# A change to a kernel

A Trainium2 kernel in raw Bass. Each change is traced through the code before it is run; then its result is given, and at the end why.

## The inputs

From the reference program:

~~~python
D_MODEL = 1024
BATCH = 1
SEQ = 512
DEPTH = 1
DEC_BATCH = 8
DEC_SEQ = 1
PAST_LEN = 2048
PAGE_SIZE = 128
HEAD_DIM = 64
D_MIX = D_MODEL
GROUP_W = D_MIX // 4
C_CONV = GROUP_W
H_NSA = GROUP_W // HEAD_DIM
H_MOBA = GROUP_W // HEAD_DIM
C_POOL = GROUP_W
CONV_W = 31
L_CMP = 32
CMP_STRIDE = 16
L_SEL = 64
N_SEL = 16
WINDOW = 512
MOBA_BLOCK = 256
MOBA_TOPK = 3
POOL_WINDOWS = (2, 4, 8, 16)
POOL_GROUPS = len(POOL_WINDOWS)
POOL_GW = C_POOL // POOL_GROUPS
POOL_MAX = max(POOL_WINDOWS)
D_FF = 4 * D_MODEL
ALPHA = (2 * DEPTH) ** 0.25
BETA = (8 * DEPTH) ** -0.25
LN_EPS = 1e-5
Q_CHUNK = 64
WIN_QBLOCK = 128
ATTN_SCALE = HEAD_DIM ** -0.5
N_CONV_IN = 2 * C_CONV
N_NSA_Q = H_NSA * HEAD_DIM
N_NSA_KV = 6 * HEAD_DIM
N_NSA_G = 3 * H_NSA
N_MOBA_IN = 3 * H_MOBA * HEAD_DIM
N_POOL_IN = C_POOL
N_IN = N_CONV_IN + N_NSA_Q + N_NSA_KV + N_NSA_G + N_MOBA_IN + N_POOL_IN
IN_SPLITS = tuple(int(s) for s in np.cumsum([N_CONV_IN, N_NSA_Q, N_NSA_KV, N_NSA_G, N_MOBA_IN]))
~~~

The reference program's inputs, by name, type and shape:

~~~text
x_prompt: float32 [1, 512, 1024]
x_sample: float32 [8, 1, 1024]
cache_moba_kv: float32 [1, 160, 128, 2, 4, 64]
cache_nsa_kv: float32 [1, 160, 128, 4, 64]
state_nsa_win: float32 [1, 8, 512, 2, 64]
state_conv: float32 [1, 8, 30, 256]
state_pool: float32 [1, 8, 15, 256]
page_table: int32 [8, 16]
w_in: float32 [1, 1024, 2188]
conv_dw: float32 [1, 31, 256]
conv_dw_b: float32 [1, 256]
conv_ln_g: float32 [1, 256]
conv_ln_b: float32 [1, 256]
conv_pw: float32 [1, 256, 256]
nsa_cmp_pos: float32 [1, 2, 32, 64]
nsa_cmp_w1: float32 [1, 2, 2048, 64]
nsa_cmp_w2: float32 [1, 2, 64, 64]
pool_w: float32 [1, 4, 64, 64]
pool_scale: float32 [1, 256]
w_out: float32 [1, 1024, 1024]
ln1_g: float32 [1, 1024]
ln1_b: float32 [1, 1024]
w_up: float32 [1, 1024, 4096]
w_down: float32 [1, 4096, 1024]
ln2_g: float32 [1, 1024]
ln2_b: float32 [1, 1024]
~~~

## The kernel

This version passes the check below. Parts that the changes do not touch are left out, as marked.

~~~python
import concourse.bass as bass
from concourse import mybir
from contextlib import ExitStack
import numpy as np
F32 = mybir.dt.float32
F32R = mybir.dt.float32r
BF16 = mybir.dt.bfloat16
I32 = mybir.dt.int32
ALU = mybir.AluOpType
ACT = mybir.ActivationFunctionType
AX = mybir.AxisListType
P = 128
D = 1024
KT = D // P
T, B = 512, 8
NT = T + B
HALF = NT // 2
NX = NT + 2
H, HD = 4, 64
PAGE, PAGES = 128, 16
NPOOL = 160
NCHUNK = 128
NCMP = NCHUNK - 1
NCMP_P = T // 16 - 1
NSELB = 33
CW = 31
ALPHA = 2.0 ** 0.25
EPS = 1e-5
NEG = -1e30
FF = 4 * D
NG = 4
QT = T // P
S_CMP, S_Q, S_KSEL, S_KWIN, S_V, S_GATE, S_CA, S_CG, S_PO, S_MQ, S_MK, S_MV = 0, 1, 3, 4, 5, 6, 7, 9, 11, 13, 15, 17
NSLOT = 19
PANEL_SLOT = [S_CA, S_CG, S_CMP, S_Q, S_Q + 1, S_CA + 1, S_CG + 1, S_PO, S_PO + 1, S_MQ, S_MQ + 1,
              S_KSEL, S_V, S_MK, S_MK + 1, S_MV, S_MV + 1]
NSA_PANEL = 5
N_IN_PANELS = len(PANEL_SLOT)
NGATE, GW = 12, 32
ROW_SLOTS = [(S_GATE, S_KSEL, S_V, S_KWIN), (S_Q, S_Q + 1, S_MQ, S_MQ + 1), (S_MK, S_MK + 1, S_MV, S_MV + 1)]
MIX_SLOT = [S_CA, S_CA + 1, S_Q, S_Q + 1, S_MQ, S_MQ + 1, S_PO, S_PO + 1]
MIX_ORDER = [0, 1, 6, 7, 2, 3, 4, 5]
OUT0 = N_IN_PANELS
FFN = []
# ... lines 45 to 47 left out
N_PANELS = FF0 + len(FFN)
NRAW, NW = 3, 2
NCONSTS = 7
C_ID, C_MASK, C_COVER, C_DELTA, C_HM, C_INVC, C_INVW, C_PICK, C_GSUM = 0, 128, 318, 351, 359, 363, 395, 397, 413
NCONST = 425
M_ID, M_CAUS, M_CMP = 0, 128, 256
V_DW, V_DWB, V_CG, V_CB, V_PS, V_G1, V_B1, V_G2, V_B2, V_POS, V_W2, V_PW, V_PO = (
    0, 62, 64, 66, 68, 70, 78, 86, 94, 102, 134, 198, 710)
NVEC = 966
ROWS = [r for _i in range(QT) for r in [("cmp", 0, _i)] + [(_k, _t, _i) for _k in ("sel", "win") for _t in range(2)]]
NR0 = len(ROWS)
ROWS += [("moba", _t, _i) for _i in reversed(range(QT)) for _t in range(2)]
NR = len(ROWS)
COLS = [c for _t in range(2) for c in [("cmp", _t, 0)] + [(_k, _t, _j) for _k in ("sel", "win") for _j in range(QT)]]
COLS += [("moba", _t, _j) for _t in range(2) for _j in range(QT)]
NC = len(COLS)
OUTS_OF = [("nsa", 0), ("nsa", 1), ("moba", 0), ("moba", 1)]
BRANCH = {"cmp": 0, "sel": 1, "win": 2, "moba": 3}
def out_of(n):
    kind, t, j = COLS[n]
    return OUTS_OF.index(("moba" if kind == "moba" else "nsa", t))
COL_FIRST = [n == 0 or out_of(n) != out_of(n - 1) for n in range(NC)]
COL_LAST = [n == NC - 1 or out_of(n) != out_of(n + 1) for n in range(NC)]
MU = B * 4
def col_banks(n):
    return (0, 3) if COLS[n][0] == "moba" and n % 2 else (4, 5)
ATT_PANEL = 13
ROW_PIECES = (4, 9, 9, 6)
MU1, UNIT = 16, 4.4
NCN = sum(c[0] != "moba" for c in COLS)
ALONE = 25
TAPS = [(k, 0) for k in range(ALONE)]
for _q in range(CW):
    TAPS += [(ALONE + _q, 0)] * (ALONE + _q < CW) + [(_q, 1)]
TAPS_BEHIND = {1: 4, 2: 3, 3: 6, 4: 6, 5: 6, 6: 11, 7: 10, 8: 8, 9: 8}
PIECES = 4
X_POOL = (4, 7)
def timeline():
    tl = [("load_x", 0), ("load_panel", 1), ("load_small", 0), ("load_panel", 2), ("load_w1", 0)]
    for k in range(KT):
        tl += [("xsplit", k)] + ([("split", 0, k // 2)] if k % 2 == 0 else [])
    def panel(i, mid=()):
        out = []
        ahead = 2 if i >= OUT0 else 1
        if i + ahead < N_PANELS and i + ahead != OUT0:
            out.append(("split", i + ahead))
        if i + NRAW + ahead - 1 < N_PANELS and (i >= OUT0 or i + NRAW < OUT0):
            out.append(("load_panel", i + NRAW + ahead - 1))
        out.append(("mm", i))
        out += list(mid)
        out.append(("evac", i))
        return out
    def spread(atoms, extras):
        out = []
        n = len(atoms)
        for q, s in enumerate(atoms):
            out.append(s)
            out += [e for e in extras[q * len(extras) // n:(q + 1) * len(extras) // n] if e]
        return out
    def pieces(i, first, n, extras):
        out = [s for s in panel(i) if s[0] not in ("mm", "evac")]
        atoms = [s for q in range(n) for s in (("mm", i, q, n), ("row", first + q))]
        if i == ATT_PANEL:
            rows_ = [s for s in atoms if s[0] == "row"]
            mms = [s for s in atoms if s[0] == "mm"]
            return out + mms[:2] + [("kv", B), ("csc", 0)] + mms[2:] + [("zcols", 0), ("evac", i)] + spread(rows_, extras)
        if i == N_IN_PANELS - 1:
            atoms = [s for q in range(n) for s in (("mm", i, q, n + 2), ("row", first + q))]
            return out + spread(atoms, extras) + [("lse", 0), ("lse", 1)] + [("mm", i, q, n + 2) for q in (n, n + 1)] + [("evac", i)]
        return out + spread(atoms[:-1] + [("evac", i), atoms[-1]], extras)
    def merged(*streams):
        steps = [s for stream in streams for s in stream]
        return [s for _, s in sorted(steps, key=lambda p: p[0])]
    taps = 0
    pending = []
    att = 0
    M = lambda lo, hi: [s for u in range(lo, hi) for s in (("mu", u), ("mp", u - 1))]
# ... lines 125 to 202 left out
    def tail(n, m):
        out = {1: [("xsum", n)]}.get(m, [])
        out = out + [("pre", n, k) for k in {2: (3, 4), 3: (5,), 4: (6, 7)}.get(m, ())]
        return out + [("xs", n, k) for k in {2: (0,), 3: (1, 2), 4: (3, 4), 5: (5,), 6: (6,), 7: (7,)}.get(m, ())]
# ... lines 207 to 221 left out
TL = timeline()
Y_POOL_SUB = (3, 4, 5, 6, 7)
Y_ORDER = range(KT)
ACC = []
# ... lines 226 to 234 left out
NACCF = ACC.index(("mm", FF0))
PAIR = [1 if NACC0 <= n < NACC1 else n % 2 if n < NACCF else (0, 1, 3)[(n - NACCF) % 3] for n in range(len(ACC))]
ACC_NO = {k: n for n, k in enumerate(ACC)}
def split_no(n):
    return PIECES + n
def reader(key):
    kind, n = key
    if kind == "mm":
        return int(n >= OUT0)
    return {"pool": 0, "gate": 0, "cmean": 1, "cvar": 0, "cpw": 0}[kind]
def nread(key):
    r = reader(key)
    return sum(reader(k) == r for k in ACC[:ACC_NO[key] + 1])
USES = [[], [], [], []]
# ... lines 249 to 260 left out
def nth(bank, step):
    return USES[bank].index(step)
def build(nc, a, o):
    ctx = ExitStack()
    with ctx:
        def sem(name):
            return ctx.enter_context(nc.semaphore(name))
        at = [16512]
        def place(name, shape, dt=F32, offset=None):
            size = 4
            for s in shape[1:]:
                size *= s
            if offset is None:
                offset = at[0]
                at[0] += (size + 31) // 32 * 32
            return nc.alloc_sbuf_tensor_at(name, shape, dt, offset=offset)
        o_xres = at[0]
        xres = place("xres", [P, KT, NT])
        o_op = at[0]
        opH = place("opH", [P, KT, NT], F32R)
        opL = place("opL", [P, KT, NT], F32R)
        o_raw = at[0]
        raw = place("raw", [P, NRAW, KT * P])
# ... lines 284 to 295 left out
        PT = place("PT", [P, 2, 2, T], F32, o_a + 16384)
# ... lines 297 to 299 left out
        WB = place("WB", [B, 13, P], F32, o_op + 2 * NT * 4)
# ... lines 301 to 311 left out
        def centred(eng, n, k):
            if k < 3:
                eng.wait_ge(ln_d, 3 * n + k + 1)
            else:
                read(eng, ("mm", (OUT0, N_PANELS - KT)[n] + k))
# ... lines 317 to 320 left out
        def wslot(i):
            return i % NW if i < OUT0 else (i - OUT0) % (NW + 1)
        def wtiles(two, third, i):
            return third[:, :, :] if wslot(i) == NW else two[:, wslot(i)]
        def wuser(i):
            return max([m for m in range(i) if wslot(m) == wslot(i)], default=None)
# ... lines 327 to 333 left out
        OM = place("OM", [P, MU, HD], F32, o_a)
# ... lines 335 to 349 left out
        QM = place("QM", [P, 2, B, 32])
# ... lines 351 to 399 left out
        psum = ctx.enter_context(nc.psum_tensor("psum", [P, 8, 512], F32))
        def acc(key):
            p = PAIR[ACC_NO[key]]
            return psum[:, 2 * p:2 * p + 2, :]
        def read(eng, key):
            eng.wait_ge(acc_read[reader(key)], nread(key))
        def bank_read(eng, k, step):
            eng.wait_ge(bfree[k], nth(k, step) + 1)
        raw_in = [sem(f"raw_in{i}") for i in range(NRAW)]
        xk_in = [sem(f"x_in{k}") for k in range(KT)]
        x_in, small_in, w1_in, ids_in = sem("x_in"), sem("small_in"), sem("w1_in"), sem("ids_in")
# ... lines 411 to 414 left out
        out_state, out_z, out_y, out_early, out_conv, out_rows = (
            sem("out_state"), sem("out_z"), sem("out_y"), sem("out_early"), sem("out_conv"), sem("out_rows"))
        xh_done, xl_done = sem("xh_done"), sem("xl_done")
        h_done, l_done, mm_done = sem("h_done"), sem("l_done"), sem("mm_done")
        acc_read = [sem("acc_read_by_scalar"), sem("acc_read_by_vector")]
        const_done = sem("const_done")
        vch, ach, pch, vtap, vln = sem("vector_chain"), sem("scalar_chain"), sem("gpsimd_chain"), sem("tap_done"), sem("ln_scaled")
        bias_in = sem("bias_in")
        xc_done, cmp_mm, cmp_t1, cmp_u, cmp_th, hid_done, kv_mm, kc_done = (
# ... lines 424 to 428 left out
            sem("zr_mm"), sem("zc_mm"), sem("vn_done"), sem("gate_t"), sem("gate_done"))
        qk_done, max_done, exp_done, sum_done, ln_done, x_done, xt_mm, xth_done, cq_done, cexp_done, pv_done, o_done, pick_done = (
            sem("qk_done"), sem("max_done"), sem("exp_done"), sem("sum_done"), sem("log_done"), sem("shift_done"), sem("shift_t"),
            sem("shift_h"), sem("cq_done"), sem("cexp_done"), sem("pv_done"), sem("o_done"), sem("pick_done"))
        pool_d, pool_mm = sem("pool_d"), sem("pool_mm")
        cm_mm, csq_done, cv_mm, cn_done, cth, cact, cpw_mm = (
            sem("cm_mm"), sem("csq_done"), sem("cv_mm"), sem("cn_done"), sem("cth"), sem("cact"), sem("cpw_mm"))
        bfree = [sem(f"bank_free{k}") for k in range(4)]
        csc_mm, csc_exp, csc_done, ctr_mm, ctr_done, cimp_mm = (
            sem("csc_mm"), sem("csc_exp"), sem("csc_done"), sem("ctr_mm"), sem("ctr_done"), sem("cimp_mm"))
        win_mm, win_exp, win_l = sem("win_mm"), sem("win_exp"), sem("win_l")
        ms_mm, mmax, mt_mm, mp_mm, om_done = (
            sem("ms_mm"), sem("mmax"), sem("mt_mm"), sem("mp_mm"), sem("om_done"))
        stat_mm, comb_sub, comb_exp, wb_done, back_mm = (
            sem("stat_mm"), sem("comb_sub"), sem("comb_exp"), sem("wb_done"), sem("back_mm"))
        pscaled, st_mm, spv_mm, md_done, mpv_mm, fin_o, fin_mm = (
            sem("pscaled"), sem("st_mm"), sem("spv_mm"), sem("md_done"), sem("mpv_mm"), sem("fin_o"), sem("fin_mm"))
        mixh, mixl = sem("mixh"), sem("mixl")
        gate_in, gate_mm = sem("gate_weights_in"), sem("gate_mm")
        ln_mm, ln_d, ln_sq, lnv_mm, ln_std, ln_n, ln_h, ln_l = (
            sem("ln_mm"), sem("ln_d"), sem("ln_sq"), sem("lnv_mm"), sem("ln_std"), sem("ln_n"), sem("ln_h"), sem("ln_l"))
        xsum_done, smean_mm, dsum_done, qsum_done, ln_dsq, ln_var, ln_r, ln_c, ln_e, ln_m, up_t, wcol_done, ln_pre = (
            sem("xsum_done"), sem("smean_mm"), sem("dsum_done"), sem("qsum_done"), sem("ln_dsq"), sem("ln_var"), sem("ln_r"),
            sem("ln_c"), sem("ln_e"), sem("ln_m"), sem("up_t"), sem("wcol_done"), sem("ln_pre"))
        relu_done, sq_done, hidh_done, hid_l_done = sem("relu_done"), sem("sq_done"), sem("hidh_done"), sem("hid_l_done")
        block = ctx.enter_context(nc.Block())
        @block.sync
        def _(sp_):
            def load_panel(i):
                if i >= NRAW:
                    sp_.wait_ge(l_done, split_no(i - NRAW))
                if OUT0 <= i < OUT0 + NRAW:
                    sp_.wait_ge(spv_mm, i - OUT0 + 1)
                dst = raw[:, i % NRAW, :]
                sp_.dma_start(dst, a["panels"][i]).then_inc(raw_in[i % NRAW], 16)
            def pages(first, n):
                return nc.values_load_multi_w_load_instructions(
                    page_ids[0:1, first:first + n], [mybir.EngineType.SP])[1]
            def load_unit(q):
                for p, v in enumerate(pages(q * 4, 4)):
                    sp_.dma_start(moba_ring[q % 4][:, p, :],
                                  a["moba_pages"][bass.ds(v, 1)].rearrange("a p n -> (a p) n")).then_inc(moba_in[q % 4], 16)
            for kind, n, *part in TL:
                if kind == "load_panel":
                    load_panel(n)
                elif kind == "load_x" and n == 0:
                    for k in range(KT):
                        sp_.dma_start(xres[:, k, :], a["xT"][:, k, :]).then_inc(xk_in[k], 16)
                        if k == 0:
                            sp_.dma_start(wgate[:, :], a["w_gate"]).then_inc(gate_in, 16)
                            load_panel(0)
                elif kind == "load_small":
                    sp_.dma_start(page_ids[:, :], a["page_table"]).then_inc(ids_in, 16)
                    sp_.dma_start(cst[:, :], a["consts"]).then_inc(small_in, 16)
                    sp_.dma_start(vec[:, :], a["vecs"]).then_inc(small_in, 16)
                elif kind == "load_w1":
                    sp_.dma_start(w1[:, :, :], a["w1"]).then_inc(w1_in, 16)
                    sp_.wait_ge(ids_in, 16)
                elif kind == "load_state":
                    sp_.dma_start(sc[:, :, :, :], a["state_convT"]).then_inc(state_in, 16)
                    sp_.dma_start(sp[:, :, :, :], a["state_poolT"]).then_inc(state_in, 16)
                elif kind == "load_nsa":
                    if n == 1:
                        sp_.wait_ge(cmp_mm, 1)
                    if n >= 2:
                        sp_.wait_ge(ssel_mm, n - 1)
                    for p, v in enumerate(pages(n * PAGES, PAGES)):
                        sp_.dma_start(nsa_ring[:, n % 2, p, :],
                                      a["nsa_pages"][bass.ds(v, 1)].rearrange("a p n -> (a p) n")).then_inc(nsa_in[n % 2], 16)
# ... lines 498 to 504 left out
                elif kind == "out_early":
                    read(sp_, ("mm", PANEL_SLOT.index(S_PO + 1)))
                    sp_.dma_start(o["z_cmp"], zT[:, S_CMP, :]).then_inc(out_early, 16)
                    sp_.dma_start(o["pool_prompt"], zT[:, S_PO:S_PO + 2, T - 15:T]).then_inc(out_early, 16)
# ... lines 509 to 514 left out
                elif kind == "load_lo":
                    sp_.wait_ge(conv_done, 1)
                    sp_.wait_ge(vtap, len(TAPS))
                    sp_.wait_ge(cpw_mm, 2)
                    sp_.wait_ge(pool_mm, 2)
# ... lines 520 to 541 left out
                elif kind == "load_x" and n == 1:
                    sp_.wait_ge(st_mm, 2 * B)
                    sp_.dma_start(xres[:, :, :], a["xT"]).then_inc(x_in, 16)
                elif kind == "ln" and n == 0:
                    sp_.dma_start(o["win_sample"][:, 0:T - 1, :], a["state_win"][:, 1:T, :]).then_inc(out_state, 16)
                elif kind == "y":
                    for k in Y_ORDER:
                        sp_.wait_ge(ln_n, KT + Y_ORDER.index(k) + 1)
                        sp_.dma_start(o["y"][:, k, :], xres[:, k, :]).then_inc(out_y, 16)
            sp_.wait_ge(out_state, 16)
            sp_.wait_ge(out_z, 16 * 4)
# ... lines 553 to 557 left out
        def _(pe):
            mm = nc.tensor.matmul
            def acc_wait(key):
                n = ACC_NO[key]
                last = [m for m in range(n) if PAIR[m] == PAIR[n]]
                if last:
                    read(pe, ACC[last[-1]])
                if n == NACCF + 2:
                    pe.wait_ge(ln_var, 1)
                if n >= NACC1 and n < NACC1 + 2:
                    for k in range(4):
                        pe.wait_ge(bfree[k], len(USES[k]))
            def gate(g):
                if g == 0:
                    pe.wait_ge(gate_in, 16)
                for hf in range(2):
                    for j in range(4):
                        k = 4 * g + j
                        if hf == 0:
                            pe.wait_ge(xk_in[k], 16)
                        last = mm(acc(("gate", 1))[32 * j:32 * j + 32, hf, 0:HALF], wgate[:, k * GW:(k + 1) * GW],
                                  xres[:, k, hf * HALF:(hf + 1) * HALF], start=(g == 0), stop=(g == 1), skip_group_check=True)
                if g == 1:
                    last.then_inc(gate_mm, 1)
            def panel(i, q=0, parts=1):
                key = ("mm", i)
# ... lines 584 to 587 left out
                        pe.wait_ge(l_done, split_no(i))
                if i < N_IN_PANELS:
                    xh, xl = opH, opL
                elif i < FF0:
                    xh, xl = opH, opL
                else:
                    kind, g, n = FFN[i - FF0]
                    if kind == "up":
                        xh, xl = oxH, oxL
                    else:
                        xh, xl = hidH[g % 2], hidL[g % 2]
                        pe.wait_ge(hid_l_done, (g + 1) * KT)
                w_h, w_l = wtiles(wH, wH3, i), wtiles(wL, wL3, i)
                order = MIX_ORDER if OUT0 <= i < FF0 else range(KT)
                for t, k in list(enumerate(order))[q * KT // parts:(q + 1) * KT // parts]:
                    if i == OUT0:
                        pe.wait_ge(mixl, t + 1)
                    if i == 0:
                        if k in X_POOL:
                            pe.wait_ge(pch, X_POOL.index(k) + 1)
                        else:
                            pe.wait_ge(xl_done, k + 1 - sum(q < k for q in X_POOL))
                        if k % 2 == 0:
                            pe.wait_ge(l_done, k // 2 + 1)
                    if i == FF0:
                        pe.wait_ge(ln_l, k + 2)
                    a_h, a_l = w_h[:, k, :], w_l[:, k, :]
                    for j, (w, x) in enumerate(((a_h, xh), (a_h, xl), (a_l, xh))):
                        for hf in range(2):
                            cols = NX - HALF if hf and x.shape[2] == NX else HALF
                            last = mm(out[:, hf, 0:cols], w, x[:, k, hf * HALF:hf * HALF + cols],
                                      start=(t == 0 and j == 0), stop=(t == KT - 1 and j == 2))
                if q == parts - 1:
                    last.then_inc(mm_done, 1)
            def compress(rhs, n):
                for kv in range(2):
                    for r in range(8):
                        last = mm(psum[:, 4, kv * 256:kv * 256 + n], w1[:, kv * 8 + r, :], rhs(kv, r),
                                  start=(r == 0), stop=(r == 7))
                last.then_inc(cmp_mm, 1)
            def cmp_kv(idx, n):
                pe.wait_ge(hid_done, idx + 1)
                if idx:
                    pe.wait_ge(kc_done, idx)
                mm(psum[0:HD, 5, 0:n], vec[0:HD, V_W2:V_W2 + HD], hu[0:HD, 0, 0:n], start=True, stop=True)
                mm(psum[0:n, 5, 256:256 + HD], hu[HD:P, 0, 0:n], vec[HD:P, V_W2:V_W2 + HD], start=True, stop=True).then_inc(kv_mm, 1)
            def sel_scores(b):
                if b >= 2:
                    pe.wait_ge(ssel_sub, b - 1)
                for j in range(4):
                    half, pg = j // 2, j % 2
                    last = mm(psum[32 * j:32 * j + 32, 6 + b % 2, :], (QNa, QNb)[half][:, b, :],
                              nsa_ring[:, b % 2, pg * 8:pg * 8 + 8, P:192], start=True, stop=True, skip_group_check=True)
                last.then_inc(ssel_mm, 1)
# ... lines 642 to 725 left out
            def bank(k, step):
                n = nth(k, step)
                if n:
                    pe.wait_ge(bfree[k], n)
                else:
                    read(pe, ACC[max(m for m in range(NACC1) if PAIR[m] == k // 2)])
# ... lines 732 to 734 left out
            for step in TL:
# ... lines 736 to 799 left out
                elif kind in ("cmean", "cvar"):
                    acc_wait(step)
                    if kind == "cmean":
                        pe.wait_ge(conv_done, 1)
                        pe.wait_ge(vtap, len(TAPS))
                    else:
                        pe.wait_ge(csq_done, 1)
# ... lines 807 to 913 left out
                elif kind == "spv":
                    b = n
                    if b == 0:
                        pe.wait_ge(bfree[3], len(USES[3]))
                        mm(psum[:, 3, :], zeros[:, :], Psel[:, 0, :], start=True, stop=False, skip_group_check=True)
                    pe.wait_ge(selv_in[b], 16 * PAGES)
                    out = [psum[32 * j:32 * j + H, 3, b * HD:(b + 1) * HD] for j in range(4)]
                    V = selV[b]
# ... lines 922 to 960 left out
                elif kind == "smean":
                    if n == 0:
                        pe.wait_ge(cexp_done, NC)
                        pe.wait_ge(o_done, len(OUTS_OF))
                    else:
                        pe.wait_ge(ln_c, 1)
# ... lines 967 to 970 left out
                elif kind == "ln":
                    if n == 1:
                        read(pe, ACC[max(m for m in range(len(ACC)) if PAIR[m] == 3)])
                    for bank0, buf, last_tile, done, sig in ((4, xsum, xres[:, KT - 1, :], dsum_done, ln_mm), (6, qsum, sqb[:, (KT - 1) % 2, :], qsum_done, lnv_mm)):
                        pe.wait_ge(done, KT - 1 + n * (KT - 2))
                        for hf in range(2):
# ... lines 977 to 984 left out
                        last.then_inc(sig, 1)
        @block.scalar
        def _(act):
            fn = nc.scalar.activation
            steps = [0]
            def chain(ins):
                steps[0] += 1
                ins.then_inc(ach, 1)
                act.wait_ge(ach, steps[0])
            def zview(ap):
                return ap.rearrange("p (a b) -> p a b", a=2)
            up_no = 0
            for step in TL:
                kind, n, *part = step
                if kind == "xsplit":
                    act.wait_ge(xk_in[n], 16)
                    fn(opH[:, n, :], xres[:, n, :], ACT.Copy).then_inc(xh_done, 1)
                elif kind == "split":
                    act.wait_ge(raw_in[n % NRAW], 16 * (n // NRAW + 1))
                    if wuser(n) is not None:
                        act.wait_ge(mm_done, wuser(n) + 1)
                    elif wslot(n) == NW:
                        act.wait_ge(mp_mm, MU)
                        act.wait_ge(st_mm, 2 * B)
                    if n in (OUT0, OUT0 + 1):
                        act.wait_ge(spv_mm, B - 1)
                    cols = slice(part[0] * 2 * P, (part[0] + 1) * 2 * P) if part else slice(0, KT * P)
                    fn(wtiles(wH, wH3, n).rearrange("p a b -> p (a b)")[:, cols], raw[:, n % NRAW, cols], ACT.Copy).then_inc(h_done, 1)
                elif kind == "evac" and n < N_IN_PANELS:
                    act.wait_ge(mm_done, n + 1)
                    slot, src = PANEL_SLOT[n], acc(("mm", n))[:, :, 0:HALF]
                    if slot in (S_Q, S_Q + 1, S_MQ, S_MQ + 1):
                        last = fn(zview(zT[:, slot, :]), src, ACT.Copy, scale=HD ** -0.5)
                    elif slot in (S_CA, S_CA + 1):
                        last = fn(zview(zT[:, slot, :]), src, ACT.Copy, scale=0.5)
                    elif slot in (S_CG, S_CG + 1):
                        last = fn(zview(zT[:, slot, :]), src, ACT.Tanh, scale=0.5)
# ... lines 1022 to 1028 left out
                elif kind == "gate" and n == 1:
                    act.wait_ge(gate_mm, 1)
                    fn(zview(zT[:, S_GATE, :]), acc(step)[:, :, 0:HALF], ACT.Copy).then_inc(acc_read[0], 1)
                elif kind in ("cmpp", "nsa"):
# ... lines 1033 to 1177 left out
                elif kind == "msplit":
# ... lines 1179 to 1184 left out
                    if n == 6:
                        act.wait_ge(o_done, len(OUTS_OF))
                        bank_read(act, 1, ("finm", 0))
                    k = MIX_ORDER[n]
                    fn(opH[:, k, :], zT[:, MIX_SLOT[k], :], ACT.Copy).then_inc(mixh, 1)
                elif kind == "evac" and n >= FF0 and FFN[n - FF0][0] == "up":
                    g, m = FFN[n - FF0][1:]
# ... lines 1192 to 1194 left out
                    if m == 0 and g >= 2:
                        act.wait_ge(mm_done, FF0 + FFN.index(("down", g - 2, KT - 1)) + 1)
                    fn(hidH[g % 2][:, m, :], relu[:, up_no % 2, :], ACT.Square).then_inc(hidh_done, 1)
                    up_no += 1
                elif kind == "xs":
# ... lines 1200 to 1206 left out
                    if n == 0:
                        fn(oxH[:, k, 0:NT], xres[:, k, :], ACT.Copy, scale=vec[:, V_G1 + k:V_G1 + k + 1]).then_inc(ln_h, 1)
                    if k >= 2:
                        act.wait_ge(qsum_done, n * (KT - 1) + max(k - 2, 1))
                    fn(sqb[:, k % 2, :], xres[:, k, :], ACT.Square).then_inc(ln_sq, 1)
                elif kind == "lnv":
                    act.wait_ge(ln_mm, n + 1)
# ... lines 1214 to 1217 left out
                elif kind == "x1a":
                    act.wait_ge(ln_m, n + 1)
                    fn(xres[:, n, :], xres[:, n, :], ACT.Identity, bias=vec[:, V_B1 + n:V_B1 + n + 1],
                       scale=vec[:, V_G1 + n:V_G1 + n + 1]).then_inc(ln_n, 1)
                elif kind == "y":
                    for q, k in enumerate(Y_ORDER):
                        act.wait_ge(vln, 4 + q)
                        fn(xres[:, k, :], xres[:, k, :], ACT.Identity, bias=vec[:, V_B2 + k:V_B2 + k + 1],
                           scale=vec[:, V_G2 + k:V_G2 + k + 1]).then_inc(ln_n, 1)
        @block.gpsimd
        def _(pool):
            steps = [0]
            def chain(ins):
                steps[0] += 1
                ins.then_inc(pch, 1)
                pool.wait_ge(pch, steps[0])
            for buf, value in ((mean1024[:, :], 1.0 / D), (mean256[:, :], 1.0 / 256), (onesc, 1.0), (epsc, EPS),
                               (QNa[:, :, :], 0.0), (QNb[:, :, :], 0.0), (QM[:, :, :, :], 0.0)):
                nc.gpsimd.memset(buf, value).then_inc(const_done, 1)
            up_no = 0
            for kind, n, *part in TL:
                if kind == "xsplit" and n in X_POOL:
                    pool.wait_ge(xh_done, n + 1)
                    steps[0] += 1
                    nc.gpsimd.tensor_tensor(opL[:, n, :], xres[:, n, :], opH[:, n, :].bitcast(F32), ALU.subtract).then_inc(pch, 1)
                if kind == "pdiff":
                    read(pool, ("mm", PANEL_SLOT.index(S_PO + 1)))
                    tt, copy = nc.gpsimd.tensor_tensor, nc.gpsimd.tensor_copy
                    x = zT[:, S_PO + n, :]
                    if n == 0:
                        pool.wait_ge(small_in, 32)
                        pool.wait_ge(state_in, 32)
                        for t in range(2):
                            copy(sp[:, t, :, 15], zT[:, S_PO + t, T:NT])
                    else:
                        pool.wait_ge(pool_mm, 1)
                    def double(dst, src, w):
                        copy(dst[:, 0:w], src[:, 0:w])
                        chain(tt(dst[:, w:T], src[:, w:T], src[:, 0:T - w], ALU.add))
                    double(pa, x, 1)
                    double(pb, pa, 2)
                    if n == 1:
                        double(pa, pb, 4)
                        double(pb, pa, 8)
                    w0, w1_ = ((2, 4), (8, 16))[n]
                    for lo, s in ((0, pa), (HD, pb)):
                        q = slice(lo, lo + HD)
                        tt(pb[q, 0:16], s[q, 0:16], cst[q, C_INVC + 16 * n:C_INVC + 16 * n + 16], ALU.mult)
                        chain(nc.gpsimd.tensor_scalar(pb[q, 16:T], s[q, 16:T], cst[q, C_INVW + n:C_INVW + n + 1], None, ALU.mult))
                    for lo, w in ((0, w0), (HD, w1_)):
                        rows = slice(lo, lo + HD)
                        chain(copy(pb[rows, T:NT], sp[rows, n, :, 15]))
                        for k in range(1, w):
                            chain(tt(pb[rows, T:NT], pb[rows, T:NT], sp[rows, n, :, 15 - k], ALU.add))
                    chain(nc.gpsimd.tensor_scalar(pb[:, T:NT], pb[:, T:NT], cst[:, C_INVW + n:C_INVW + n + 1], None, ALU.mult))
                    tt(pb[:, :], pb[:, :], x, ALU.subtract).then_inc(pool_d, 1)
                if kind == "selv" and n // 4 % 2 == 1:
                    if n == 4:
# ... lines 1276 to 1282 left out
                elif kind == "xsum":
                    if n == 1:
                        pool.wait_ge(ln_mm, 1)
                    read(pool, ("mm", (OUT0, N_PANELS - KT)[n] + 1))
                    nc.gpsimd.tensor_tensor(xsum, xres[:, 0, :], xres[:, 1, :], ALU.add).then_inc(xsum_done, 1)
                elif kind == "xs" and 1 <= part[0] < KT - n:
                    k = part[0]
                    centred(pool, n, k)
                    if k > 1:
                        pool.wait_ge(dsum_done, n * (KT - 1) + k - 1)
                    nc.gpsimd.tensor_tensor(xsum, xres[:, 0, :] if k == 1 else xsum, xres[:, k, :], ALU.add).then_inc(dsum_done, 1)
                    pool.wait_ge(ln_sq, n * KT + k + 1)
                    if k > 1:
                        pool.wait_ge(qsum_done, n * (KT - 1) + k - 1)
                    nc.gpsimd.tensor_tensor(qsum, sqb[:, 0, :] if k == 1 else qsum, sqb[:, k % 2, :], ALU.add).then_inc(qsum_done, 1)
                elif kind == "x1":
                    if n == 0:
# ... lines 1300 to 1302 left out
                        pool.wait_ge(ln_sq, KT)
                    nc.gpsimd.tensor_tensor(xres[:, n, :], xres[:, n, :], dmean, ALU.subtract).then_inc(ln_e, 1)
                    pool.wait_ge(ln_e, n + 1)
                    nc.gpsimd.tensor_tensor(xres[:, n, :], xres[:, n, :], std[:, :], ALU.mult).then_inc(ln_m, 1)
                elif kind == "y":
                    pool.wait_ge(ln_c, 2)
                    pool.wait_ge(ln_sq, 2 * KT)
                    for q, k in enumerate(Y_POOL_SUB):
                        nc.gpsimd.tensor_tensor(xres[:, k, :], xres[:, k, :], dmean, ALU.subtract).then_inc(ln_e, 1)
                elif kind == "evac" and n >= FF0 and FFN[n - FF0][0] == "up":
                    pool.wait_ge(relu_done, up_no + 1)
                    if up_no >= 2:
                        pool.wait_ge(hid_l_done, up_no - 1)
                    nc.gpsimd.tensor_tensor(hsq[:, up_no % 2, :], relu[:, up_no % 2, :], relu[:, up_no % 2, :], ALU.mult).then_inc(sq_done, 1)
                    up_no += 1
        @block.vector
        def _(dve):
            tt, ts, stt, red = nc.vector.tensor_tensor, nc.vector.tensor_scalar, nc.vector.scalar_tensor_tensor, nc.vector.tensor_reduce
            steps = [0]
            def chain(ins):
                steps[0] += 1
                ins.then_inc(vch, 1)
                dve.wait_ge(vch, steps[0])
            def zview(ap):
                return ap.rearrange("p (a b) -> p a b", a=2)
            def spread(ap, m):
                return ap.unsqueeze(len(ap.shape)).to_broadcast(list(ap.shape) + [m])
            def spread_at(ap, axis, m):
                shape = list(ap.shape)
                return ap.unsqueeze(axis).to_broadcast(shape[:axis] + [m] + shape[axis:])
            up_no = hid_no = 0
            taps = 0
            for step in TL:
                kind, n, *part = step
                if kind == "xsplit":
                    if n in X_POOL:
                        continue
                    dve.wait_ge(xh_done, n + 1)
                    tt(opL[:, n, :], xres[:, n, :], opH[:, n, :].bitcast(F32), ALU.subtract).then_inc(xl_done, 1)
                elif kind == "split":
                    dve.wait_ge(h_done, part[0] + 1 if part else split_no(n))
                    cols = slice(part[0] * 2 * P, (part[0] + 1) * 2 * P) if part else slice(0, KT * P)
                    tt(wtiles(wL, wL3, n).rearrange("p a b -> p (a b)")[:, cols], raw[:, n % NRAW, cols],
                       wtiles(wH, wH3, n).rearrange("p a b -> p (a b)")[:, cols].bitcast(F32), ALU.subtract).then_inc(l_done, 1)
                elif kind == "cmpp" or kind == "nsa":
                    idx = 0 if kind == "cmpp" else n + 1
                    m = NCMP if idx else NCMP_P
                    if idx == 0:
                        read(dve, ("mm", PANEL_SLOT.index(S_CMP)))
                        dve.wait_ge(small_in, 32)
                        for kv in range(2):
                            rows = zT[kv * HD:kv * HD + HD, S_CMP, 0:T].rearrange("p (c r s) -> p s r c", r=8, s=2)
                            for s in range(2):
                                nc.vector.tensor_copy(xc[s * HD:s * HD + HD, kv, :, 0:32], rows[:, s])
                        nc.vector.tensor_copy(xc[:, :, :, 32:34], vec[:, V_POS:V_POS + 32].rearrange("p (k r h) -> p k r h", k=2, r=8)).then_inc(xc_done, 1)
                        dve.wait_ge(bias_in, 1)
                        chain(tt(bias[:, :], bias_parts[:, 0:1], bias_parts[:, 1:2], ALU.add))
                    dve.wait_ge(cmp_t1, idx + 1)
                    for lo, at_ in ((0, 0), (HD, 256)):
                        q = slice(lo, lo + HD)
                        last = stt(hu[q, 2, 0:m], psum[q, 4, at_:at_ + m], bias[q, :], hu[q, 1, 0:m], ALU.add, ALU.add)
                    last.then_inc(cmp_u, 1)
                    if kind == "nsa":
                        dve.wait_ge(ssel_mm, n + 1)
                        s = psum[:, 6 + n % 2, :].rearrange("p (s r) -> p s r", s=8)
                        chain(red(nmS[:, n, :], s, AX.X, ALU.max, negate=True))
                        if n == 0:
                            dve.wait_ge(xh_done, KT)
                            dve.wait_ge(xl_done, KT - len(X_POOL))
                            dve.wait_ge(pch, len(X_POOL))
                            dve.wait_ge(gate_mm, 1)
                        tt(Psel[:, n, :].rearrange("p (s r) -> p s r", s=8), s, spread(nmS[:, n, :], HD), ALU.add).then_inc(ssel_sub, 1)
                    dve.wait_ge(cmp_th, idx + 1)
                    if idx:
                        dve.wait_ge(kv_mm, idx)
                    stt(hu[:, 0, 0:m], hu[:, 1, 0:m], 1.0, hu[:, 2, 0:m], ALU.add, ALU.mult).then_inc(hid_done, 1)
                elif kind == "kv" and n:
                    dve.wait_ge(ssel_exp, n)
                    red(lS[:, n - 1, :], Psel[:, n - 1, :].rearrange("p (s r) -> p s r", s=8), AX.X, ALU.add)
                elif kind in ("qn", "qm"):
                    read(dve, ("mm", PANEL_SLOT.index(S_Q + 1) if kind == "qn" else PANEL_SLOT.index(S_MQ + 1)))
                    dve.wait_ge(const_done, NCONSTS)
                    for h in range(H):
                        base = HD * (h % 2)
                        if kind == "qn":
                            nc.vector.tensor_copy(QNa[0:HD, :, h], zT[base:base + HD, S_Q + h // 2, T:NT])
                            last = nc.vector.tensor_copy(QNb[HD:P, :, h], zT[base:base + HD, S_Q + h // 2, T:NT])
                        else:
                            last = nc.vector.tensor_copy(QM[base:base + HD, h // 2, :, h], zT[base:base + HD, S_MQ + h // 2, T:NT])
                    last.then_inc(qn_done if kind == "qn" else qm_done, 1)
                elif kind == "glu":
                    read(dve, ("mm", PANEL_SLOT.index(S_CG + n)))
                    if n == 0:
                        dve.wait_ge(small_in, 32)
# ... lines 1397 to 1444 left out
                elif kind == "lse":
                    lo, hi = ((0, NGATE), (NGATE, 16))[n]
                    L = lR[:, :, lo:hi]
# ... lines 1448 to 1454 left out
                    dve.wait_ge(ln_done, n + 1)
                    tt(nmR[:, :, lo:hi], nmR[:, :, lo:hi], L, ALU.subtract).then_inc(x_done, 1)
                elif kind == "lset":
                    lo, hi = ((0, NGATE), (NGATE, 16))[n]
                    dve.wait_ge(xth_done, n + 1)
                    tt(shift[32:32 + hi - lo, n, :], psum[0:hi - lo, 2 + n, :], shift[0:hi - lo, n, :].bitcast(F32), ALU.subtract).then_inc(bfree[2 + n], 1)
                elif kind == "cmean":
                    dve.wait_ge(cm_mm, 1)
# ... lines 1463 to 1531 left out
                elif kind == "stat":
                    NM, LL = eb[:, 0], eb[:, 1]
# ... lines 1534 to 1549 left out
                elif kind == "statm":
                    NM, LL = eb[:, 0], eb[:, 1]
# ... lines 1552 to 1558 left out
                elif kind == "own":
                    NM, LL = eb[:, 0], eb[:, 1]
# ... lines 1561 to 1572 left out
                elif kind in ("comba", "combm"):
                    NM, LL, E = eb[:, 0], eb[:, 1], eb[:, 2]
# ... lines 1575 to 1684 left out
                elif kind == "msplit":
# ... lines 1686 to 1688 left out
                    k = MIX_ORDER[n]
                    tt(opL[:, k, :], zT[:, MIX_SLOT[k], :], opH[:, k, :].bitcast(F32), ALU.subtract).then_inc(mixl, 1)
                elif kind == "evac" and OUT0 <= n < FF0:
                    dve.wait_ge(mm_done, n + 1)
# ... lines 1693 to 1695 left out
                elif kind == "evac" and n >= FF0:
                    fkind, g, m = FFN[n - FF0]
                    if fkind == "up":
# ... lines 1699 to 1705 left out
                        dve.wait_ge(wcol_done, up_no + 1)
                        stt(buf, dmul, wcol[:, up_no % 3, 1:2], buf, ALU.mult, ALU.subtract).then_inc(up_t, 1)
                        up_no += 1
                    if hid_no < up_no - (fkind == "up"):
                        dve.wait_ge(sq_done, hid_no + 1)
                        dve.wait_ge(hidh_done, hid_no + 1)
                        hg, hm_ = [(g_, m_) for k_, g_, m_ in FFN if k_ == "up"][hid_no]
                        tt(hidL[hg % 2][:, hm_, :], hsq[:, hid_no % 2, :], hidH[hg % 2][:, hm_, :].bitcast(F32), ALU.subtract).then_inc(hid_l_done, 1)
                        hid_no += 1
                    if fkind == "down":
# ... lines 1716 to 1721 left out
                elif kind == "pre":
                    k = part[0]
                    dve.wait_ge(smean_mm, n + 1)
                    if n == 0:
                        dve.wait_ge(x_in, 16)
                    stt(zview(xres[:, k, :]), psum[:, 4:6, 0:HALF], -4.0 / ALPHA if n == 0 else -4.0, zview(xres[:, k, :]), ALU.mult, ALU.add).then_inc(ln_pre, 1)
                    dve.wait_ge(ln_pre, n * 5 + k - 2)
                elif kind == "xs":
                    k = part[0]
                    dve.wait_ge(smean_mm, n + 1)
                    if k < 3:
                        read(dve, ("mm", (OUT0, N_PANELS - KT)[n] + k))
                        stt(zview(xres[:, k, :]), psum[:, 4:6, 0:HALF], -4.0, zview(xres[:, k, :]), ALU.mult, ALU.add).then_inc(ln_d, 1)
                    if n == 0:
                        if k == 0:
# ... lines 1737 to 1743 left out
                        stt(oxL[:, k, 0:NT], xres[:, k, :], vec[:, V_G1 + k:V_G1 + k + 1], oxH[:, k, 0:NT].bitcast(F32),
                            ALU.mult, ALU.subtract).then_inc(ln_l, 1)
                elif kind == "lnv":
                    dve.wait_ge(lnv_mm, n + 1)
                    dve.wait_ge(ln_dsq, n + 1)
                    tt(zview(std[:, :]), psum[:, 6:8, 0:HALF], zview(dmul), ALU.subtract).then_inc(ln_var, 1)
                    if n == 1:
                        dve.wait_ge(ln_c, 2)
                        dve.wait_ge(ln_sq, 2 * KT)
                        for k in (0, 1, 2):
                            tt(zview(xres[:, k, :]), zview(xres[:, k, :]), psum[:, 4:6, 0:HALF], ALU.subtract).then_inc(vln, 1)
                    dve.wait_ge(ln_std, n + 1)
                    if n == 0:
# ... lines 1757 to 1763 left out
                elif kind == "y":
                    for k in Y_ORDER:
                        if k in Y_POOL_SUB:
                            dve.wait_ge(ln_e, KT + Y_POOL_SUB.index(k) + 1)
                        else:
                            dve.wait_ge(vln, 3)
                        tt(xres[:, k, :], xres[:, k, :], std[:, :], ALU.mult).then_inc(vln, 1)
def layouts(x):
    f = lambda v: np.ascontiguousarray(v)
# ... lines 1773 to 1785 left out
    def panel(w, rows, c):
        return w[rows][:, c].reshape(KT, P, len(c)).transpose(1, 0, 2)
    allr = slice(0, D)
    panels = [panel(w_in, allr, cols[s]) for s in PANEL_SLOT]
    panels += [panel(x["w_out"][0], allr, r(t * P)) for t in range(KT)]
    for kind, g, n in FFN:
# ... lines 1792 to 1806 left out
    vec = np.zeros((P, NVEC), np.float32)
    def put(at, v, rows=slice(0, P)):
        v = np.asarray(v).reshape(v.shape[0], -1)
        vec[rows, at:at + v.shape[1]] = v
# ... lines 1811 to 1826 left out
    def rows(v):
        v = np.pad(v, ((0, 0), (0, 1), (0, 0)))
        return f(v.transpose(2, 0, 1).reshape(2, P, B, v.shape[1]).transpose(1, 0, 2, 3))
# ... lines 1830 to 1863 left out
OUTS = {"y": (P, KT, NT), "z_cmp": (P, NT), "z_ksel": (HD, NT), "z_kwin": (HD, NT), "z_v": (P, NT), "z_moba": (P, 4, NT),
        "win_sample": (B, T, P), "conv_prompt": (P, 2, CW - 1), "conv_sample": (P, 2, B, CW),
        "pool_prompt": (P, 2, 15), "pool_sample": (P, 2, B, 16)}
def kernel(**inputs):
# ... lines 1868 to 1872 left out
    a = {k[3:]: nc.dram_tensor(k, v.shape, mybir.dt.from_np(v.dtype), kind="ExternalInput").ap() for k, v in arrays.items()}
    o = {k: nc.dram_tensor("out_" + k, s, F32, kind="ExternalOutput").ap() for k, s in OUTS.items()}
# ... lines 1875 to 1892 left out
~~~

## The check

Each version is built for the chip and then run in the instruction-level simulator with its race detector on. The run must end, and the outputs must be finite and agree with the reference within bounds. A version can fail by a data race, a semaphore race, a deadlock, NaN or inf, wrong values, a read of memory that it has not written, or a refusal by the build. The simulator fills memory that was never written with NaN and refuses most reads of bytes that still belong to an earlier tile. The race detector takes semaphore waits and drains, with what follows from them, as order. Queue order serves between TensorE's matmuls and transposes, except in the row-tile case below; on another engine it does not order a compute instruction's write after an earlier compute instruction's read, whatever the distance. It also counts as data races, when nothing orders them, two engines on one PSUM bank and 32-partition quadrant, reads included; two matmuls from different row tiles of one tiling mode into one bank and quadrant; and two Pool instructions in which different Q7 cores both read or both write the same 16 partitions, the cores being counted from each operand's start partition. A wait on an engine's compute instruction covers its earlier compute instructions. Most reads of SBUF or PSUM bytes last written under another tensor's name are refused, padding included.

## Change 1, to the kernel above

~~~diff
--- before.py
+++ after.py
@@ -81,7 +81,6 @@
     TAPS += [(ALONE + _q, 0)] * (ALONE + _q < CW) + [(_q, 1)]
 TAPS_BEHIND = {1: 4, 2: 3, 3: 6, 4: 6, 5: 6, 6: 11, 7: 10, 8: 8, 9: 8}
 PIECES = 4
-X_POOL = (4, 7)
 def timeline():
     tl = [("load_x", 0), ("load_panel", 1), ("load_small", 0), ("load_panel", 2), ("load_w1", 0)]
     for k in range(KT):
@@ -444,7 +443,7 @@
         pscaled, st_mm, spv_mm, md_done, mpv_mm, fin_o, fin_mm = (
             sem("pscaled"), sem("st_mm"), sem("spv_mm"), sem("md_done"), sem("mpv_mm"), sem("fin_o"), sem("fin_mm"))
         mixh, mixl = sem("mixh"), sem("mixl")
-        gate_in, gate_mm = sem("gate_weights_in"), sem("gate_mm")
+        gate_in, gate_mm, raw0_first = sem("gate_weights_in"), sem("gate_mm"), sem("raw0_first_half_in")
         ln_mm, ln_d, ln_sq, lnv_mm, ln_std, ln_n, ln_h, ln_l = (
             sem("ln_mm"), sem("ln_d"), sem("ln_sq"), sem("lnv_mm"), sem("ln_std"), sem("ln_n"), sem("ln_h"), sem("ln_l"))
         xsum_done, smean_mm, dsum_done, qsum_done, ln_dsq, ln_var, ln_r, ln_c, ln_e, ln_m, up_t, wcol_done, ln_pre = (
@@ -474,9 +473,11 @@
                 elif kind == "load_x" and n == 0:
                     for k in range(KT):
                         sp_.dma_start(xres[:, k, :], a["xT"][:, k, :]).then_inc(xk_in[k], 16)
-                        if k == 0:
+                        if k < 2:
+                            half = slice(k * KT * P // 2, (k + 1) * KT * P // 2)
+                            sp_.dma_start(raw[:, 0, half], a["panels"][0][:, half]).then_inc(raw_in[0] if k else raw0_first, 16)
+                        if k == 3:
                             sp_.dma_start(wgate[:, :], a["w_gate"]).then_inc(gate_in, 16)
-                            load_panel(0)
                 elif kind == "load_small":
                     sp_.dma_start(page_ids[:, :], a["page_table"]).then_inc(ids_in, 16)
                     sp_.dma_start(cst[:, :], a["consts"]).then_inc(small_in, 16)
@@ -603,10 +604,7 @@
                     if i == OUT0:
                         pe.wait_ge(mixl, t + 1)
                     if i == 0:
-                        if k in X_POOL:
-                            pe.wait_ge(pch, X_POOL.index(k) + 1)
-                        else:
-                            pe.wait_ge(xl_done, k + 1 - sum(q < k for q in X_POOL))
+                        pe.wait_ge(xl_done, k + 1)
                         if k % 2 == 0:
                             pe.wait_ge(l_done, k // 2 + 1)
                     if i == FF0:
@@ -1000,7 +998,10 @@
                     act.wait_ge(xk_in[n], 16)
                     fn(opH[:, n, :], xres[:, n, :], ACT.Copy).then_inc(xh_done, 1)
                 elif kind == "split":
-                    act.wait_ge(raw_in[n % NRAW], 16 * (n // NRAW + 1))
+                    if part and part[0] < PIECES // 2:
+                        act.wait_ge(raw0_first, 16)
+                    else:
+                        act.wait_ge(raw_in[n % NRAW], 16 * (n // NRAW + 1))
                     if wuser(n) is not None:
                         act.wait_ge(mm_done, wuser(n) + 1)
                     elif wslot(n) == NW:
@@ -1236,10 +1237,6 @@
                 nc.gpsimd.memset(buf, value).then_inc(const_done, 1)
             up_no = 0
             for kind, n, *part in TL:
-                if kind == "xsplit" and n in X_POOL:
-                    pool.wait_ge(xh_done, n + 1)
-                    steps[0] += 1
-                    nc.gpsimd.tensor_tensor(opL[:, n, :], xres[:, n, :], opH[:, n, :].bitcast(F32), ALU.subtract).then_inc(pch, 1)
                 if kind == "pdiff":
                     read(pool, ("mm", PANEL_SLOT.index(S_PO + 1)))
                     tt, copy = nc.gpsimd.tensor_tensor, nc.gpsimd.tensor_copy
@@ -1335,8 +1332,6 @@
             for step in TL:
                 kind, n, *part = step
                 if kind == "xsplit":
-                    if n in X_POOL:
-                        continue
                     dve.wait_ge(xh_done, n + 1)
                     tt(opL[:, n, :], xres[:, n, :], opH[:, n, :].bitcast(F32), ALU.subtract).then_inc(xl_done, 1)
                 elif kind == "split":
@@ -1368,8 +1363,7 @@
                         chain(red(nmS[:, n, :], s, AX.X, ALU.max, negate=True))
                         if n == 0:
                             dve.wait_ge(xh_done, KT)
-                            dve.wait_ge(xl_done, KT - len(X_POOL))
-                            dve.wait_ge(pch, len(X_POOL))
+                            dve.wait_ge(xl_done, KT)
                             dve.wait_ge(gate_mm, 1)
                         tt(Psel[:, n, :].rearrange("p (s r) -> p s r", s=8), s, spread(nmS[:, n, :], HD), ALU.add).then_inc(ssel_sub, 1)
                     dve.wait_ge(cmp_th, idx + 1)
~~~

### Trace

1. Hunks in order.
 - Top level: `X_POOL = (4, 7)` is deleted.
 - Semaphores: `raw0_first` is added beside `gate_in, gate_mm`.
 - SP `load_x` 0: panel 0 is loaded into `raw[:, 0, ...]` as two halves, after x tiles 0 and 1. The first half signals `raw0_first` and the second `raw_in[0]`. The `wgate` load moves from k = 0 to k = 3, and `load_panel(0)` goes.
 - PE `panel`, i == 0: the `pch` wait goes and `xl_done >= k + 1` serves for every k.
 - ACT `split`: pieces 0 and 1 wait on `raw0_first`, all others on `raw_in`.
 - Pool: its two `xsplit` subtractions into `opL` tiles 4 and 7 go, with two `pch` increments.
 - DVE `xsplit`: the `continue` goes, so DVE writes all eight `opL` tiles.
 - DVE `nsa` n == 0: `xl_done >= KT` replaces `xl_done >= 6` and `pch >= 2`.

2. Is any use of `X_POOL` left? The printed uses were the definition, PE `panel`, Pool `xsplit`, DVE `xsplit` and the DVE `nsa` guard, and each is edited. The left-out lines cannot be searched; no printed line keeps the name.

3. Halves of panel 0. `KT * P` = 1024, so k = 0 gives columns 0:512 and k = 1 gives 512:1024. They are disjoint and together cover slot 0. The destination `raw[:, 0, half]` is [128, 512]. The old call copied `a["panels"][i]` into the [128, 1024] slice `raw[:, i % NRAW, :]`, which suggests a [128, 1024] source, and slicing that by `[:, half]` gives [128, 512]. The host packing is in left-out lines of `layouts`, so the shape is inferred from that copy only.

4. Does each split piece wait for its own bytes? `timeline` emits `("split", 0, k // 2)` for k = 0, 2, 4, 6, hence pieces 0 to 3.
 - ACT takes `cols` of 256: 0:256 and 256:512 for pieces 0 and 1, and 512:768 and 768:1024 for pieces 2 and 3.
 - With `PIECES // 2` = 2, pieces 0 and 1 wait for `raw0_first` = 16, and pieces 2 and 3 for `raw_in[0]` = 16 * (0 + 1).
 - The boundary at 512 agrees with the DMA boundary. The full 16 means all data has landed, by the Trainium skill's DMA page.
 - DVE reads the same columns of `raw` after `h_done >= part[0] + 1`, behind the ACT wait.

5. Counts after panel 0. `raw_in[0]` gets 16 from the second half and 16 from panel 3; panel 3's split waits for 16 * (3 // 3 + 1) = 32. Could panel 3's DMA feed the first wait too early? `load_panel(3)` waits on `l_done >= split_no(0)` = 4 + 0 = 4, meaning all four pieces are subtracted. Piece 3 stands behind ACT's wait at 16, so the two DMAs on the semaphore are never in flight together. That same wait also orders the rewrite of both halves of slot 0. `raw0_first` has one DMA in total. Neither can be met by a wrong increment.

6. Non-panel-0 splits: `part` is an empty list there, hence false, and the old wait is taken. Panels 1 and 2 load through `load_panel` with `raw_in[1]` and `raw_in[2]` at 16. Unchanged.

7. Can SP stall? In `load_x` 0 there is no SP wait at all; ten DMAs for x and the panel halves and one for `wgate` are issued straight through. `gate(0)` on PE waits for `gate_in >= 16` and the `xk_in` semaphores. Moving the load to k = 3 only delays it, and nothing in the SP queue before it depends on PE. No cycle is formed.

8. `xl_done` arithmetic. DVE now increments once for each `xsplit` n = 0..7 in order, so the value k + 1 follows tile k. PE loops `range(KT)` for i = 0: k = 0 waits 1, k = 4 waits 5 (formerly `pch` 1), k = 7 waits 8. The old formula for k = 5 was 6 - 1 = 5; it becomes 6, matching the extra increment. DVE waits `xh_done >= n + 1`, which ACT raises after each copy, and ACT waits only for DMAs at those steps (`wuser(0)` is None and `wslot(0)` is 0). No circular wait.

9. Operand legality: the added DVE instructions are the same `tt(opL, xres, opH.bitcast(F32), subtract)` already run for n = 0, with three SBUF operands all starting at partition 0. Tiles 4 and 7 have the shapes of their neighbours.

10. Reuse of `xres`. The `Psel` write at `nsa` 0 follows guards that look like protection for the bytes of `xres`. Readers of those bytes were ACT (`xh_done` 8), DVE, Pool tiles 4 and 7, and PE gate matmuls (`gate_mm`). With Pool gone, DVE's eight subtractions are covered by `xl_done >= KT`, value 8, all issued earlier in TL. The guard remains complete and reachable.

11. What did the removed `pch` waits carry besides `opL`? Pool's memsets precede its old subtractions, so PE's and DVE's waits on `pch` also covered `mean1024`, `mean256`, `onesc`, `epsc`, `QNa`, `QNb` and `QM`. Does a consumer lose its only order?
 - DVE `qn`/`qm` wait `const_done >= NCONSTS` = 7, matching seven memsets, before writing `QNa`, `QNb` and `QM`.
 - PE's `sel_scores` reads both buffers whole; DVE signals `qn_done` after that wait. The PE wait itself is left out.
 - `cmean` waits `vtap >= len(TAPS)`; if the taps run on DVE after `qn`, the memset order follows. Of the remaining constants, `mean1024` and `epsc` serve later statistics. The timeline order and some waits are left out, so this edge rests on partial evidence.

12. Pool's own numbering. `steps[0]` formerly reached 2 before `pdiff`; both increments and both counts are gone together, so the first `chain` now signals and waits 1. Printed uses of `pch` elsewhere are removed. The old Pool wait on `xh_done` is gone, but `pdiff` begins with `read(pool, ("mm", ...))` on ACT's later evacuation, which lies after all eight `xsplit` copies and panel 0's matmuls.

13. Semaphore number: one is added to a list that in the printed text is below the 256 on the core, of which some are reserved. No SBUF grows.

14. Forecast. No printed line yields a fault. The riskiest new access is the ACT read of `raw` columns 256:512 in piece 1 behind `raw0_first`; `half` for k = 0 ends at 512 and closes it. The remaining doubt is a left-out consumer that leaned on `pch` for Pool's constants, which `const_done` in `qn` most likely covers. A pass is expected.

Verdict before the run: it passes the check (chance of passing: 88 in 100).

### Result

The version passed the check. It also gave the right result on a Trainium2 chip.

## Why change 1 passed

A near version failed with a semaphore race:

~~~text
SemaphoreRace: Activation (I-9102) waits for semaphore $100 raw_in0 >= 16, which can be met by SP (I-144) (incremented it to 16) and also by SP (I-146) (incremented it to 32): on hardware the wait may pass after either.
~~~

From that version to this one:

~~~diff
--- before.py
+++ after.py
@@ -444,5 +444,5 @@
             sem("pscaled"), sem("st_mm"), sem("spv_mm"), sem("md_done"), sem("mpv_mm"), sem("fin_o"), sem("fin_mm"))
         mixh, mixl = sem("mixh"), sem("mixl")
-        gate_in, gate_mm = sem("gate_weights_in"), sem("gate_mm")
+        gate_in, gate_mm, raw0_first = sem("gate_weights_in"), sem("gate_mm"), sem("raw0_first_half_in")
         ln_mm, ln_d, ln_sq, lnv_mm, ln_std, ln_n, ln_h, ln_l = (
             sem("ln_mm"), sem("ln_d"), sem("ln_sq"), sem("lnv_mm"), sem("ln_std"), sem("ln_n"), sem("ln_h"), sem("ln_l"))
@@ -476,5 +476,5 @@
                         if k < 2:
                             half = slice(k * KT * P // 2, (k + 1) * KT * P // 2)
-                            sp_.dma_start(raw[:, 0, half], a["panels"][0][:, half]).then_inc(raw_in[0], 16)
+                            sp_.dma_start(raw[:, 0, half], a["panels"][0][:, half]).then_inc(raw_in[0] if k else raw0_first, 16)
                         if k == 3:
                             sp_.dma_start(wgate[:, :], a["w_gate"]).then_inc(gate_in, 16)
@@ -999,8 +999,8 @@
                     fn(opH[:, n, :], xres[:, n, :], ACT.Copy).then_inc(xh_done, 1)
                 elif kind == "split":
-                    if n == 0:
-                        act.wait_ge(raw_in[0], 16 * (part[0] // 2 + 1))
+                    if part and part[0] < PIECES // 2:
+                        act.wait_ge(raw0_first, 16)
                     else:
-                        act.wait_ge(raw_in[n % NRAW], 16 * (n // NRAW + 1 + (n % NRAW == 0)))
+                        act.wait_ge(raw_in[n % NRAW], 16 * (n // NRAW + 1))
                     if wuser(n) is not None:
                         act.wait_ge(mm_done, wuser(n) + 1)
~~~

The change loads panel 0 as two DMAs that may be in flight together, so the likeliest break is the ACT wait in front of the first split. It holds because each half has its own semaphore: `.then_inc(raw_in[0] if k else raw0_first, 16)`. Pieces 0 and 1 read columns 0:512 behind `act.wait_ge(raw0_first, 16)`. Pieces 2 and 3 read 512:1024 behind `raw_in[0]` at 16 * (0 + 1) = 16.

In the near version both halves incremented `raw_in[0]`, and pieces 0 and 1 waited for 16 * (part[0] // 2 + 1) = 16. Its message names the two SP increments, to 16 and to 32, either of which can meet that wait. The Trainium skill's DMA page states the rule: with two DMAs in flight on one semaphore, early completions of the second can fill the count before the first has landed, so each in-flight slot needs its own. ACT could then split stale columns; that was not run on a chip.

Panel 3 brings `raw_in[0]` to 32, but `sp_.wait_ge(l_done, split_no(i - NRAW))`, value 4, holds its DMA until piece 3 is subtracted, so the wait at 16 has only one DMA to meet it. The move of `opL` tiles 4 and 7 to DVE is closed by `pe.wait_ge(xl_done, k + 1)` and `dve.wait_ge(xl_done, KT)`.

The trace in hindsight. Step 5 decided it: one DMA in all on `raw0_first`, which the near version lacked, and panel 3 held until `l_done` reaches 4, which the near version's diff leaves unchanged. Step 4 supplied the column boundary at 512 that makes the two waits match the two halves.

Step 3 inferred the source shape from the old copy. Step 10 inferred that `Psel` reuses the bytes of `xres`, since its placement is left out. Step 11 inferred that other consumers of Pool's constants have their own order. Step 13 judged the semaphore count from the printed names only. The pass settles these for the check: the source slices, no unordered read of the constants was reported, and the semaphores fit. Step 14 named the split behind `raw0_first` as the riskiest access; the near version failed at the wait of those pieces, though over the shared semaphore and not over the column boundary that step 14 weighed.

To carry over. When one load is cut into two DMAs whose parts are consumed separately, check that no two DMAs in flight share the semaphore of a partial wait, and recount the later waits on the semaphore that remains.
